# A change to a kernel

A Trainium2 kernel in raw Bass. Each change is traced through the code before it is run; then its result is given, and at the end why.

## The inputs

From the reference program:

~~~python
D_MODEL = 1024
BATCH = 1
SEQ = 512
DEPTH = 2
CTX_LEN = 256
GRID_W = 64
HEAD_DIM = 64
N_MIXERS = 4
GROUP_WIDTH = D_MODEL // N_MIXERS
GROUP_HEADS = GROUP_WIDTH // HEAD_DIM
Q_BLOCK = 128
MLA_NOPE = HEAD_DIM
MLA_ROPE = HEAD_DIM // 2
MLA_V = HEAD_DIM
MLA_KV_RANK = D_MODEL // 8
SWA_KV_HEADS = GROUP_HEADS // 2
SWA_WINDOW = 128
SWA_BLOCK = 128
NA_KH = 8
NA_KW = 16
NA_QB_W = 16
NA_KB_W = NA_QB_W + NA_KW
RET_CHUNK = 128
PEER_HEADS = 8
PEER_NKEYS = 128
PEER_EXPERTS = PEER_NKEYS * PEER_NKEYS
PEER_TOPK = 16
PEER_DKEY = 256
PEER_TOKEN_BLOCK = 128
ADA_CHUNKS = 6
ROPE_BASE = 10000.0
EPS = 1e-6
NEG_INF = -1e30
IN_SPLITS = (
    GROUP_HEADS * (MLA_NOPE + MLA_ROPE),
    MLA_KV_RANK,
    MLA_ROPE,
    GROUP_HEADS * HEAD_DIM,
    SWA_KV_HEADS * HEAD_DIM,
    SWA_KV_HEADS * HEAD_DIM,
    GROUP_WIDTH,
    GROUP_WIDTH,
    GROUP_WIDTH,
    GROUP_WIDTH,
    GROUP_WIDTH,
    GROUP_WIDTH,
    GROUP_WIDTH,
    GROUP_WIDTH,
)
def setup_inputs(seed: int = 0) -> dict:
    key = jax.random.key(seed)
    ks = jax.random.split(key, 26)
    f32 = jnp.float32
    L, D, H = DEPTH, D_MODEL, GROUP_HEADS
    nrm = lambda k, shape, s: jax.random.normal(k, shape, f32) * s
    gain = lambda k, shape: 1.0 + 0.02 * jax.random.normal(k, shape, f32)
    decay0 = jnp.asarray(np.log(2.0 ** (5 + np.arange(H)) - 1.0), f32)
    return {
        "x": nrm(ks[0], (BATCH, SEQ, D), 1.0),
        "c": nrm(ks[1], (BATCH, D), 1.0),
        "ctx": nrm(ks[2], (BATCH, CTX_LEN, D), 1.0),
        "c_ctx": nrm(ks[3], (D,), 1.0),
        "ada_w": nrm(ks[4], (L, D, ADA_CHUNKS * D), 0.5 * D ** -0.5),
        "ada_b": nrm(ks[5], (L, ADA_CHUNKS * D), 0.01),
        "norm_mix_g": gain(ks[6], (L, D)),
        "w_in": nrm(ks[7], (L, D, IN_WIDTH), D ** -0.5),
        "mla_kv_norm_g": gain(ks[8], (L, MLA_KV_RANK)),
        "mla_w_ukv": nrm(ks[9], (L, MLA_KV_RANK, H * (MLA_NOPE + MLA_V)), MLA_KV_RANK ** -0.5),
        "swa_sink": nrm(ks[10], (L, H), 0.5),
        "na_rpb": nrm(ks[11], (L, H, 2 * NA_KH - 1, 2 * NA_KW - 1), 0.1),
        "ret_decay_f": decay0 + nrm(ks[12], (L, H), 0.1),
        "ret_decay_b": decay0 + nrm(ks[13], (L, H), 0.1),
        "ret_gn_f": gain(ks[14], (L, GROUP_WIDTH)),
        "ret_gn_b": gain(ks[15], (L, GROUP_WIDTH)),
        "mix_beta": gain(ks[16], (L, D)),
        "w_out": nrm(ks[17], (L, D, D), D ** -0.5),
        "norm_ffn_g": gain(ks[18], (L, D)),
        "peer_wq": nrm(ks[19], (L, D, PEER_HEADS * PEER_DKEY), D ** -0.5),
        "peer_k1": nrm(ks[20], (L, PEER_NKEYS, PEER_DKEY // 2), (PEER_DKEY // 2) ** -0.5),
        "peer_k2": nrm(ks[21], (L, PEER_NKEYS, PEER_DKEY // 2), (PEER_DKEY // 2) ** -0.5),
        "peer_u": nrm(ks[22], (L, PEER_EXPERTS, D), D ** -0.5),
        "peer_v": nrm(ks[23], (L, PEER_EXPERTS, D), 0.5),
        "final_norm_g": gain(ks[24], (D,)),
    }
def setup_inputs(seed=0):
    import zlib
    import numpy as np
    out = dict(_drawn_inputs(seed))
    spreads = {}
    factors = {'ada_b': 2.798,
     'norm_mix_g': 4.054,
     'mla_kv_norm_g': 8.0,
     'swa_sink': 8.0,
     'na_rpb': 8.0,
     'ret_gn_f': 7.492,
     'ret_gn_b': 7.307,
     'mix_beta': 5.813,
     'norm_ffn_g': 24.704,
     'final_norm_g': 8.216}
    for name, (base, spread) in spreads.items():
        noise = np.random.default_rng([zlib.crc32(name.encode()), seed]).standard_normal(out[name].shape)
        drawn = base * np.exp(spread * noise) if base else spread * noise
        out[name] = jnp.asarray(drawn.astype(out[name].dtype))
    for name, factor in factors.items():
        out[name] = (out[name] * factor).astype(out[name].dtype)
    return out
~~~

## The kernel

This version passes the check below. Parts that the changes do not touch are left out, as marked.

~~~python
from contextlib import ExitStack
import numpy as np
import concourse.bass as bass
from concourse import mybir
F32 = mybir.dt.float32
U32 = mybir.dt.uint32
ALU = mybir.AluOpType
ACT = mybir.ActivationFunctionType
AX = mybir.AxisListType.X
P = 128
D = 1024
KD = D // P
# ... lines 13 to 16 left out
TOK = NCTX + NLAT
# ... lines 18 to 32 left out
MOD_ORDER = ("mla", "swa", "na")
MOD_PAIRS = {"mla": (0, 1, 3, 4, 6, 7, 9, 10), "swa": (0, 2, 4, 6, 8, 10), "na": (0, 2, 4, 6, 8, 10)}
MOD_KINDS = {"mla": (0, MOD_FIRST, 8), "swa": (1, 0, 6), "na": (1, 6, 6)}
# ... lines 36 to 86 left out
        both = np.stack([np.cos(ang), np.sin(ang)], 1).astype(np.float32)
# ... lines 88 to 108 left out
def attention_items(kind, layer):
    items = []
    for t in range(CT if layer == LAYERS - 1 else 0, TILES):
        for h in range(HEADS):
            if t < CT:
                spans = [(0, NCTX)]
            elif kind == "mla":
# ... lines 116 to 180 left out
def att_base(kind, layer):
    per = [HEADS * TILES, HEADS * (TILES - CT)]
    return 3 * per[0] * layer + ("mla", "swa", "na").index(kind) * per[layer]
# ... lines 184 to 187 left out
def build(nc, a, out):
    ctx = ExitStack()
    with ctx:
# ... lines 191 to 198 left out
        hT = sb("hT", [P, KD, TOK])
        yT = sb("yT", [P, KD, TOK])
        wring = sb("wring", [P, WRING, GROUP_K, CH])
        ident = sb("ident", [P, P])
# ... lines 203 to 218 left out
        ps = ctx.enter_context(nc.psum_tensor("ps", [P, 8, 512], F32))
# ... lines 220 to 270 left out
        dgs = view(99 * K, [DGRING, HD]); gtab = view(95 * K, [4, NCTX]); final_gain = hT[:, 0:4, 0:NCTX]
# ... lines 272 to 291 left out
        def _(sp):
# ... lines 293 to 313 left out
            sp.dma_start(ident[:, :], a["c_ident"]).then_inc(S("id_in"), 16)
# ... lines 315 to 357 left out
        def _(pe):
# ... lines 359 to 387 left out
            hT_or_y = [hT]
            for L in range(LAYERS):
# ... lines 390 to 440 left out
                def norm_transposes(tag, tiles, rows):
                    for i, t in list(enumerate(tiles))[AHEAD_TILES if L else 0:]:
# ... lines 443 to 445 left out
                        for k in range(KD):
                            m = pe.transpose(ps[:, 2 * (i % 2) + k // 4, (k % 4) * P:(k % 4 + 1) * P],
                                             rows(i, t)[:, k * P:(k + 1) * P], ident[:, :])
# ... lines 449 to 452 left out
                for k in range(KD):
                    pe.matmul(ps[0:32, 6, :], wkr[:, k, :], hT[:, k, 0:CH], start=(k == 0), stop=(k == KD - 1))
                for k in range(KD):
                    m = pe.matmul(ps[0:32, 7, 0:TOK - CH], wkr[:, k, :], hT[:, k, CH:TOK], start=(k == 0), stop=(k == KD - 1))
                m.then_inc(S("kr"), 1)
                def turn_kr():
                    pe.wait_ge(S("krx"), B("krx", L) + 1)
                    for t in range(TILES):
                        m = pe.transpose(ps[:, 7, TOK - CH + t * 32:TOK - CH + (t + 1) * 32], kr_cols[:, t * P:(t + 1) * P], ident[0:32, 0:32])
                    m.then_inc(S("krp"), 1)
                rows_chunk(L, range(TILES), S("c0"), turn_kr, ctx_from=384)
                pe.wait_ge(S("kre"), B("kre", L) + 1)
                def turn_latent_and_queries():
                    pe.wait_ge(S("ckn"), B("ckn", L) + TILES)
                    for t in range(TILES):
                        m = pe.transpose(ps[:, 6 + t // 4, (t % 4) * P:(t % 4 + 1) * P], ckv[:, t, :], ident[:, :])
                    m.then_inc(S("ckt"), 1)
                    pe.wait_ge(S("cke"), B("cke", L) + 1)
                    for t in range(lo, TILES):
                        pe.wait_ge(S("c0r"), B("c0r", L) + t - lo + 1)
                        if t >= CT:
                            pe.wait_ge(S("rope"), B("rope", L) + t - CT + 1)
                        if t >= lo + 2:
                            pe.wait_ge(S("qe"), B("qe", L) + t - lo - 1)
                        for h in range(HEADS):
                            m = pe.transpose(ps[0:MLA_QK, 6 + t % 2, h * P:(h + 1) * P],
                                             qrow[:, t, h * MLA_QK:(h + 1) * MLA_QK], ident[:, :])
                        m.then_inc(S("qt"), 1)
                    pe.wait_ge(S("qe"), B("qe", L) + TILES - lo)
                    pe.wait_ge(S("krr"), B("krr", L) + 1)
                    for t in range(TILES):
                        m = pe.transpose(ps[0:MLA_QK, 6 + t // 4, (t % 4) * P:(t % 4 + 1) * P], krrow[:, t, :], ident[:, :])
                    m.then_inc(S("krt"), 1)
                def c0_out(t):
                    pe.wait_ge(S("ckr"), B("ckr", L) + t + 1)
                    if t >= lo:
                        pe.wait_ge(S("c0r"), B("c0r", L) + t - lo + 1)
                rows_chunk(L, range(TILES), S("c1"), turn_latent_and_queries, ctx_from=GW, free=c0_out)
                pe.wait_ge(S("kte"), B("kte", L) + 1)
                for t in range(TILES):
                    pe.wait_ge(S("c1r"), B("c1r", L) + t + 1)
                    if t >= CT:
                        pe.wait_ge(S("rop2"), B("rop2", L) + t - CT + 1)
                    if t >= 2:
                        pe.wait_ge(S("sqe"), B("sqe", L) + t - 1)
                    for b in range(2 if t >= lo else 0):
                        pe.transpose(ps[:, 6 + t % 2, b * P:(b + 1) * P],
                                     prow[:, t % 3, b * P:(b + 1) * P],
                                     ident[:, :])
                    pe.transpose(ps[:, 6 + t % 2, 2 * P:3 * P], prow[:, t % 3, GW:GW + P],
                                 ident[:, :]).then_inc(S("sqt"), 1)
                for h in range(HEADS):
                    if h >= 2:
                        pe.wait_ge(S("kne"), B("kne", L) + h - 1)
                    b = 2 * (h % 2)
                    pe.matmul(ps[0:HD, b, :], wukv[:, h * P:h * P + HD], ckvT[:, 0:512], start=True, stop=True)
                    pe.matmul(ps[0:HD, b + 1, 0:256], wukv[:, h * P:h * P + HD], ckvT[:, 512:768],
                              start=True, stop=True).then_inc(S("kn"), 1)
                wv = wukv[:, :].rearrange("p (h e) -> p h e", e=P)[:, :, HD:P]
                for t in range(TILES):
                    if t >= 2:
                        pe.wait_ge(S("vme"), B("vme", L) + t - 1)
                    pe.matmul(ps[:, 4 + t % 2, 0:GW], ckvT[:, t * P:(t + 1) * P], wv,
                              start=True, stop=True).then_inc(S("vmm"), 1)
                pe.wait_ge(S("vme"), B("vme", L) + TILES)
                pe.wait_ge(S("kne"), B("kne", L) + HEADS)
                pe.wait_ge(S("sqe"), B("sqe", L) + TILES)
                def attention(kind):
                    ab = att_base(kind, L)
                    items = attention_items(kind, L)
                    N = len(items)
                    if kind == "mla":
                        pe.wait_ge(S("krc"), B("krc", L) + 1)
                    def ops(t, h):
                        if kind == "mla":
                            return qm[0:MLA_QK, h, :], km[0:MLA_QK, h, :]
                        r0 = HD * (h // 2) if kind == "swa" else HD * (h % 2)
                        b = h % 2 if kind == "swa" else h // 2
                        q, k = (sq, sk) if kind == "swa" else (nq, nk)
                        return q[r0:r0 + HD, b, :], k[r0:r0 + HD, 0 if kind == "swa" else b, :]
                    def scores(i):
                        t, h, spans = items[i]
                        if i >= 2:
                            pe.wait_ge(S("a_exp"), ab + i - 1)
                        q, k = ops(t, h)
                        q = q[:, t * P:(t + 1) * P]
                        at = 0
                        for first, w in spans:
                            done = 0
                            while done < w:
                                c = min(w - done, 512 - at % 512)
                                m = pe.matmul(ps[:, 2 * (i % 2) + at // 512, at % 512:at % 512 + c], q,
                                              k[:, first + done:first + done + c], start=True, stop=True)
                                done += c
                                at += c
                        m.then_inc(S("a_s"), 1)
                    def turn(i):
                        w = width(items[i][2])
                        pe.wait_ge(S("a_no"), ab + i + 1)
                        if i >= 1:
                            pe.wait_ge(S("a_pt"), ab + i)
                        for b in range(w // P):
                            m = pe.transpose(ps[:, 4 + b // 4, (b % 4) * P:(b % 4 + 1) * P],
                                             pr3[:, i % 3, b * P:(b + 1) * P], ident[:, :])
                        m.then_inc(S("a_t"), 1)
                    def value_rows(i):
                        t, h, spans = items[i]
                        rows = []
                        for first, w in spans:
                            if kind == "na" and first:
                                strip = CT + (first - NCTX) // HD
                                rows += [vn[:, strip, h * HD:(h + 1) * HD], vn[:, strip + 2, h * HD:(h + 1) * HD]]
                                continue
                            for tt in range(first // P, (first + w) // P):
                                if kind == "mla":
                                    rows.append(vm[:, tt, h * HD:(h + 1) * HD])
                                elif kind == "swa":
                                    rows.append(vs[:, tt, (h // 2) * HD:(h // 2 + 1) * HD])
                                else:
                                    rows.append(vn[:, tt, h * HD:(h + 1) * HD])
                        return rows
                    def values(p):
                        pe.wait_ge(S("a_pt"), ab + 2 * p + 2)
                        if p >= 1:
                            pe.wait_ge(S("a_ye"), ab // 2 + p)
                        both = value_rows(2 * p), value_rows(2 * p + 1)
                        last = len(both[0]) - 1
                        for b in range(last + 1):
                            for e in range(2):
                                m = pe.matmul(ps[HD * e:HD * e + HD, 7, 0:P], both[e][b], pT4[:, (2 * p + e) % 4, b * P:(b + 1) * P],
                                              start=(b == 0), stop=(b == last))
                        m.then_inc(S("a_o"), 1)
                    for i in range(N + 4):
                        if i < N:
                            scores(i)
                        if 2 <= i <= N + 1:
                            turn(i - 2)
                        p = i // 2 - 2
                        if i >= 4 and i % 2 == 0:
                            values(p)
                            if L < LAST and p in MOD_PAIRS[kind]:
                                late_parts(kind, MOD_PAIRS[kind].index(p))
                            if L < LAST and p - 1 == MOD_PAIRS[kind][-1]:
                                late_sum(kind)
                    pe.wait_ge(S("a_ye"), ab // 2 + N // 2)
                    if L < LAST:
                        pe.wait_ge(S("brow"), MOD_ORDER.index(kind) + 1)
                attention("mla")
                attention("swa")
                for b in range(4):
                    if b % 2 == 0:
                        g = take(1)
                    for k in range(KD):
                        m = pe.matmul(ps[:, b, :], by_columns(g)[:, k, b % 2 * P:(b % 2 + 1) * P], hT[:, k, NCTX:TOK], start=(k == 0), stop=(k == KD - 1))
                    for k in range(KD if lo == 0 or b >= 2 else 0):
                        m = pe.matmul(ps[:, 4 + b, 0:NCTX], by_columns(g)[:, k, b % 2 * P:(b % 2 + 1) * P],
                                      hT[:, k, 0:NCTX], start=(k == 0), stop=(k == KD - 1))
                    m.then_inc(S("c2"), 1)
                pe.wait_ge(S("c2e"), B("c2e", L) + 4)
                for b in range(4):
                    if b % 2 == 0:
                        g = take(1)
                    for k in range(KD):
                        m = pe.matmul(ps[:, b, :], by_columns(g)[:, k, b % 2 * P:(b % 2 + 1) * P], hT[:, k, NCTX:TOK], start=(k == 0), stop=(k == KD - 1))
                    for k in range(KD if lo == 0 or b < 2 else 0):
                        m = pe.matmul(ps[:, 4 + b, 0:NCTX], by_columns(g)[:, k, b % 2 * P:(b % 2 + 1) * P],
                                      hT[:, k, 0:NCTX], start=(k == 0), stop=(k == KD - 1))
                    m.then_inc(S("c3"), 1)
                pe.wait_ge(S("c3e"), B("c3e", L) + 4)
                for v in range(9):
                    if v >= 2:
                        pe.wait_ge(S("vne"), B("vne", L) + v - 1)
                    first = v * P if v < CT else NCTX + HD * (v - CT)
                    for b in range(2):
                        m = pe.transpose(ps[:, 6 + v % 2, b * P:(b + 1) * P], pr[:, b, first:first + P], ident[:, :])
                    m.then_inc(S("vnt"), 1)
                pe.wait_ge(S("vne"), B("vne", L) + 9)
                attention("na")
                rows_chunk(L, made_late(L), S("c4"))
                def turn_keys():
                    if L:
                        pe.wait_ge(S("gt"), B("gt", L) + 16 * 3)
                    pe.wait_ge(S("c4e"), B("c4e", L) + len(made_late(L)))
                    for t in range(TILES):
                        if t >= 2:
                            pe.wait_ge(S("rke"), B("rke", L) + t - 1)
                        for b in range(2):
                            m = pe.transpose(ps[:, 6 + t % 2, b * P:(b + 1) * P], rkr[:, t, b * P:(b + 1) * P], ident[:, :])
                        m.then_inc(S("rkt"), 1)
                tiles = list(range(lo, TILES))
                n = len(tiles)
                late = made_late(L)
                rows_chunk(L, late, S("c5"), turn_keys, free=lambda t: pe.wait_ge(S("c4e"), B("c4e", L) + t - late[0] + 1))
                pe.wait_ge(S("rke"), B("rke", L) + TILES)
                for t in range(TILES):
                    pe.wait_ge(S("kd"), B("kd", L) + t + 1)
                    if t >= lo:
                        pe.wait_ge(S("c5e"), B("c5e", L) + t - lo + 1)
                    for b in range(2):
                        for d in range(2):
                            m = pe.matmul(ps[:, t, (2 * b + d) * P:(2 * b + d + 1) * P], kd[:, t, d, b * P:(b + 1) * P],
                                          rv[:, t, b * P:(b + 1) * P], start=True, stop=True)
                    m.then_inc(S("u"), 1)
                pe.wait_ge(S("st"), B("st", L) + 1)
                pe.wait_ge(S("qd"), B("qd", L) + 4)
                def turn_out(j):
                    pe.wait_ge(S("ry"), B("ry", L) + j + 1)
                    if j >= 2:
                        pe.wait_ge(S("rye"), B("rye", L) + j - 1)
                    for b in range(2):
                        m = pe.transpose(ps[:, 6 + j % 2, b * P:(b + 1) * P], on[:, j % 3, b * P:(b + 1) * P], ident[:, :])
                    m.then_inc(S("ryt"), 1)
                for i in range(n + 1):
                    if i < n:
                        t = tiles[i]
                        if i >= 2:
                            pe.wait_ge(S("pfb"), B("pfb", L) + i - 1)
                        for h in range(HEADS):
# ... lines 671 to 699 left out
                hT_or_y[0] = hT
                first, rest = groups(L)
                early = rows_early(L)
                def turn_row(i):
# ... lines 704 to 707 left out
                    for k in range(KD):
                        m = pe.transpose(ps[:, b + k // 4, (k % 4) * P:(k % 4 + 1) * P], h2[:, tiles[i], k * P:(k + 1) * P], ident[:, :])
                    m.then_inc(S("n_ht"), 1)
                def first_query(j):
                    if j >= 2:
                        pe.wait_ge(S("nqe"), B("nqe", L) + j - 1)
                    for k in range(KD):
                        m = pe.matmul(ps[:, 4 + j % 2, 0:P], by_columns(wq_early[j // 2])[:, k, j % 2 * P:(j % 2 + 1) * P],
                                      hT[:, k, lo * P:(lo + 1) * P], start=(k == 0), stop=(k == KD - 1))
# ... lines 717 to 740 left out
                def query(group, n_, j, k):
                    c0, N, at = group[0] * P, len(group) * P, later_cols(n_, j)
# ... lines 743 to 749 left out
                    m = pe.matmul(ps[:, 4 + j % 2, at:N], by_columns(wq[0])[:, k, j % 2 * P:(j % 2 + 1) * P], hT[:, k, c0 + at:c0 + N],
# ... lines 751 to 771 left out
                def next_row(t):
# ... lines 773 to 775 left out
                    for k in range(KD):
                        m = pe.transpose(ps[:, 4 + 2 * (t % 2) + k // 4, (k % 4) * P:(k % 4 + 1) * P], nrow[:, t % 2, k * P:(k + 1) * P], ident[:, :])
                    m.then_inc(S("n_ht"), 1)
                wa = [None]
                def next_product(n_, k):
# ... lines 781 to 789 left out
                    m = pe.matmul(ps[:, 4 + n_ % 4, :], hT[:, k, t * P:(t + 1) * P], wsl(wa[0], k, 0, CH), start=(k == 0), stop=(k == KD - 1))
# ... lines 791 to 834 left out
        def _(act):
# ... lines 836 to 844 left out
            for L in range(LAYERS):
# ... lines 846 to 914 left out
                def norm(tag, tiles):
                    for i, t in list(enumerate(tiles))[AHEAD_TILES if L else 0:]:
                        act.wait_ge(S("n_ht"), nb_(tag, L) + i + 1)
                        b = 2 * (i % 2)
                        nc.scalar.activation(hT[:, :, t * P:(t + 1) * P],
# ... lines 920 to 970 left out
                def attention(kind):
                    ab = att_base(kind, L)
                    items = attention_items(kind, L)
                    N = len(items)
                    def y_out(p):
                        act.wait_ge(S("a_o"), ab // 2 + p + 1)
                        t = items[2 * p][0]
                        kb = {"mla": 0, "swa": 2, "na": 4}[kind] + p % 2
# ... lines 979 to 985 left out
                    for i in range(N + 4):
                        if i < N:
# ... lines 988 to 994 left out
                            nc.scalar.activation(pr3[:, i % 3, 0:w], ps[:, 2 * (i % 2):2 * (i % 2) + 2, :].rearrange("p a b -> p (a b)")[:, 0:w],
                                                 ACT.Exp, scale=MLA_SCALE if kind == "mla" else 1.0,
                                                 bias=att[:, 1, c:c + 1], accum_out=att[:, 2, c:c + 1]).then_inc(S("a_exp"), 1)
                        if 1 <= i <= N:
# ... lines 999 to 1009 left out
                attention("mla")
# ... lines 1011 to 1086 left out
                def row_out(i):
                    t, b = tiles[i], 2 * (i % 2) if i else 6
                    act.wait_ge(S("n_ht"), nb_(1, L) + i + 1)
                    nc.scalar.activation(hT[:, :, t * P:(t + 1) * P], ps[:, b:b + 2, :].rearrange("p a (k q) -> p (a k) q", q=P), ACT.Copy).then_inc(S("n_hT"), 1)
# ... lines 1091 to 1096 left out
                def query_out(group, n_, j):
                    N, at = len(group) * P, later_cols(n_, j)
# ... lines 1099 to 1101 left out
                    nc.scalar.activation(qTb[:, j % 2, at:N], ps[:, 4 + j % 2, at:N], ACT.Copy).then_inc(S("fqe"), 1)
# ... lines 1103 to 1155 left out
                def expert_gelus(i, ahead):
                    with_rest = rest and i == len(first) - 1
                    for q in range(SLOTS // BATCH):
# ... lines 1159 to 1188 left out
                        if not ahead and L < LAST:
# ... lines 1190 to 1192 left out
                            for t in range(AHEAD_TILES):
# ... lines 1194 to 1198 left out
                                if q == next_norm_at(t) + 3:
                                    act.wait_ge(S("n_ht"), nb_(0, L + 1) + t + 1)
                                    b = 4 + 2 * (t % 2)
                                    nc.scalar.activation(hT[:, :, t * P:(t + 1) * P], ps[:, b:b + 2, :].rearrange("p a (k q) -> p (a k) q", q=P), ACT.Copy).then_inc(S("n_hT"), 1)
# ... lines 1203 to 1213 left out
        def _(v):
# ... lines 1215 to 1225 left out
            v.tensor_copy(bias_to[:, 0:MOD_MOST], ident[:, 0:MOD_MOST])
            v.tensor_copy(bias_to[:, MOD_MOST:2 * MOD_MOST], ident[:, 0:MOD_MOST])
            for s in range(2):
                m = v.reduce_sum(picks[:, MOD_MOST * s:MOD_MOST * (s + 1)],
                                 ident[:, :].rearrange("p (j c e) -> p e c j", j=GROUP_K, e=2)[:, s, 0:MOD_MOST, :], AX)
# ... lines 1231 to 1247 left out
            for L in range(LAYERS):
# ... lines 1249 to 1312 left out
                def attention(kind):
                    ab = att_base(kind, L)
                    items = attention_items(kind, L)
                    N = len(items)
                    for i in range(N + 2):
                        if i < N:
# ... lines 1319 to 1335 left out
                            else:
                                v.tensor_scalar(att[:, 1, c:c + 1], att[:, 0, c:c + 1], -MLA_SCALE if kind == "mla" else -1.0, None, ALU.mult).then_inc(S("a_nm"), 1)
                        if 1 <= i <= N:
# ... lines 1339 to 1352 left out
                attention("mla")
# ... lines 1354 to 1492 left out
                def scores_in(group, n_, j):
                    N, at = len(group) * P, later_cols(n_, j)
# ... lines 1495 to 1497 left out
                    v.tensor_copy(stage[:, j % 2, at:N], ps[:, 6 + j % 2, at:N]).then_inc(S("fse"), 1)
# ... lines 1499 to 1506 left out
                link(v.tensor_tensor(ident2, ident[:, 0:HD], ident[:, HD:P], ALU.add))
# ... lines 1508 to 1697 left out
    both = np.stack([x["ret_decay_f"], x["ret_decay_b"]], 2).reshape(L, 2, 2, 2)
# ... lines 1699 to 1718 left out
~~~

## The check

Each version is built for the chip and then run in the instruction-level simulator with its race detector on. The run must end, and the outputs must be finite and agree with the reference within bounds. A version can fail by a data race, a semaphore race, a deadlock, NaN or inf, wrong values, a read of memory that it has not written, or a refusal by the build. The simulator fills memory that was never written with NaN and refuses most reads of bytes that still belong to an earlier tile.

## Change 1, to the kernel above

~~~diff
--- before.py
+++ after.py
@@ -582,9 +582,13 @@
                                 m = pe.matmul(ps[HD * e:HD * e + HD, 7, 0:P], both[e][b], pT4[:, (2 * p + e) % 4, b * P:(b + 1) * P],
                                               start=(b == 0), stop=(b == last))
                         m.then_inc(S("a_o"), 1)
+                    def keep_busy():
+                        pe.matmul(ps[:, 7, 2 * P:4 * P], ident[:, :], hT[:, 0, 0:2 * P], start=True, stop=True)
                     for i in range(N + 4):
                         if i < N:
                             scores(i)
+                        if kind != "mla" and i < N:
+                            keep_busy()
                         if 2 <= i <= N + 1:
                             turn(i - 2)
                         p = i // 2 - 2
~~~

### Trace

1. The diff, in order.
   - Hunk 1a defines `keep_busy()`: one PE matmul into `ps[:, 7, 2 * P:4 * P]`, which is bank 7, columns 256 to 511, 128 partitions. Stationary operand `ident[:, :]`, moving operand `hT[:, 0, 0:2 * P]`, `start=True, stop=True`, no increment.
   - Hunk 1b calls it after `scores(i)` when `kind != "mla"` and i < N, so in the swa and na passes of both layers.

2. Is the operand shape legal? K = 128, M = 128, N = 256 fp32 columns, 1024 bytes in bank 7 (bytes 1024 to 2047). Output is 128 partitions by 256 columns, inside one bank. Both inputs are in SBUF and are float32 as in the neighbouring matmuls. Nothing is refused here.

3. Are the inputs written? `ident` arrives under `id_in` at the start, and many transposes have used it on PE by then. `hT[:, 0, 0:256]` holds the two context tiles. `pe.matmul(ps[0:32, 6, :], wkr[:, k, :], hT[:, k, 0:CH]...)` reads the same bytes earlier in the same layer. They are therefore written. `final_gain = hT[:, 0:4, 0:NCTX]` aliases them. The line that loads it is left out, so its order against the last layer's passes cannot be settled.

4. Does the new write damage the value sums? `values(p)` writes `ps[HD * e:HD * e + HD, 7, 0:P]`, columns 0 to 127, and its groups open and stop inside one call. `keep_busy` runs between calls, and PE matmuls complete in program order. Its `start=True` clears bank 7's written bits but leaves data in place, as the Trainium skill's PSUM page states. The next `values` starts with its own `start=(b == 0)`. The finite sums survive on PE's side. The target of `late_parts` is left out; a group held open in bank 7 would already be cleared by `values`.

5. Who else touches bank 7 in these passes? `values(p)` ends with `m.then_inc(S("a_o"), 1)`. ACT's `y_out(p)` begins with `act.wait_ge(S("a_o"), ab // 2 + p + 1)` and signals `a_ye` on completion, by the wait PE keeps. The body's copy is left out, but the output exists only in bank 7, and PE's `pe.wait_ge(S("a_ye"), ab // 2 + p)` protects exactly that bank before the next `values`. `keep_busy` has no `a_ye` wait of its own.

6. Trips by hand, swa, layer 0: N = 4 * 6 = 24.
   - i = 0: `scores(0)` and `keep_busy`. The mla pass ended with `pe.wait_ge(S("a_ye"), ab // 2 + N // 2)`, so bank 7 is drained.
   - i = 2, 3: turns 0 and 1; no `values` yet.
   - i = 4: `scores(4)` after `a_exp` >= ab + 3, then `keep_busy`, `turn(2)`, `values(0)`, and `a_o` reaches ab/2 + 1. ACT may now read bank 7.
   - i = 5: `scores(5)` waits `a_exp` >= ab + 4, meaning exp of item 3, then `keep_busy` writes bank 7. No wait names `a_ye` ab/2 + 1.
   - i = 6: `scores(6)`, `keep_busy`, `turn(4)`, and only then `values(1)` waits `a_ye` >= ab/2 + 1.

7. Could `a_exp` >= ab + 4 imply `y_out(0)` indirectly? That needs `y_out(0)` before exp(3) in ACT's queue. ACT's call sits in the left-out part of its loop, but the loop is `for i in range(N + 4)`. Exp stops at N - 1 = 23, while the extra trips run to 27. The last pair, p = 11, has `values` at PE trip 26, so `y_out` lies at ACT trips about 2p + 4 or 2p + 5. For p = 0 that is trip 4 or 5, after exp(3). The wait does not cover it.

8. A middle trip, p = 5: `values(5)` at i = 14. `keep_busy` at 15 waits only for exp(13). At the last calls, i = 23 follows `values(8)` at i = 20 by three trips and `values(9)` at 22 by one; the latter is unprotected in the same way. The last layer has N = 16 and no `late_parts`, so after an even pair the gap is shorter still. The same holds for na.

9. Do disjoint columns rescue it? Columns 0 to 127 and 256 to 511 do not overlap in bytes. The Trainium skill's PSUM page says collisions go by bank and 32-partition quadrant, even for disjoint columns, for a TensorE write against a ScalarE read. All four quadrants are shared.

10. Weighing: operands, values, space and semaphore counts hold; no wait or increment was added, so no cycle arises. The open fault is PE's write to bank 7 unordered with ACT's read of it in swa, from trip 5. The forecast is a PSUM bank conflict, with some doubt left over whether the detector reports disjoint columns.

Verdict before the run: it fails with a data race (chance of passing: 20 in 100).

### Result

The version failed with a data race.

~~~text
PsumBankConflict: PSUM bank conflict (core 0): Activation READ(ps) and the earlier PE WRITE(ps) both use PSUM bank 7, partitions 0-31, and nothing orders them: the earlier instruction is PE instruction #646 and engine Activation is only synchronized with PE instructions through #641.
Prior Instruction I-1163 :  PE Matmult out=[dt.float32@ps_set+3840:[[4096, 128], [1, 256]]] in=[dt.float32@hT_set:[[6144, 128], [1, 256]], dt.float32@ident_set:[[128, 128], [1, 128]]] start_tensor_calc=True stop_tensor_calc=True tile_size=(128, 128) tile_position=(0, 0) 
Current Instruction I-10976 : ACT Activation wait:S[a_o]>=13 out=[dt.float32@yT_set+1536:[[6144, 128], [1, 128]]] in=[dt.float32@ps_set+3584:[[4096, 128], [1, 128]], 0, dt.float32@beta_set+2:[[8, 128], [1, 1]], 0] func=ActivationFunctionType.Copy  update:S[a_ye]++1
~~~

## Trying a fix

Steps 5 to 9 found this: a_o>=13 is swa pair 0 after mla's 12 pairs, and ps_set+3584 and +3840 are both bank 7. The filler needs a bank already free: bank 4 under turn's own a_pt count. Its context operand, open in step 3, moves to latents.

~~~diff
--- before.py
+++ after.py
@@ -583,11 +583,13 @@
                                               start=(b == 0), stop=(b == last))
                         m.then_inc(S("a_o"), 1)
-                    def keep_busy():
-                        pe.matmul(ps[:, 7, 2 * P:4 * P], ident[:, :], hT[:, 0, 0:2 * P], start=True, stop=True)
+                    def keep_busy(i):
+                        if i >= 3:
+                            pe.wait_ge(S("a_pt"), ab + i - 2)
+                        pe.matmul(ps[:, 4, 0:2 * P], ident[:, :], hT[:, 0, NCTX:NCTX + 2 * P], start=True, stop=True)
                     for i in range(N + 4):
                         if i < N:
                             scores(i)
                         if kind != "mla" and i < N:
-                            keep_busy()
+                            keep_busy(i)
                         if 2 <= i <= N + 1:
                             turn(i - 2)
~~~

At trip i the filler waits until item i - 3 has left banks 4 and 5, the same count that turn(i - 2) needs next. The following transposes overwrite it before a_t is raised, so no reader meets it. Earlier passes drain bank 4. The count adds no cycle. Latent columns avoid the final_gain alias. Small doubt remains over left-out users of bank 4 or hT. Chance of passing: 88 in 100.

The patched version passed the check.

The run confirms that bank 4, under the `a_pt` count, orders the filler; it was not run on a chip. The patch cures the fault. PE now waits for `a_pt` before the filler, which cannot cover that wait. The message did not call for the move of the operand to latents, and no run tested it alone. A wait on `a_ye` before the bank 7 write would also order it, but holds PE for ACT's read. Whether that wait closes a cycle depends on where ACT's loop calls `y_out`, which is left out, and it was not run.

## Why change 1 failed

The rule comes from the Trainium skill's PSUM page: two engines must not use one bank and quadrant at once, even in disjoint columns. Before the change, `values` was the printed bank 7 writer in these passes, and its `a_ye` wait protected ACT's read. The page measured overlapping TensorE writes and ScalarE reads: status 1004 and mostly wrong read data. A chip run would be exposed whenever the two overlap; not run.

The trace in hindsight. The forecast before the first run was right. Steps 6 and 9 decided it.

Step 7 placed `y_out` at "about 2p + 4 or 2p + 5", a guess over left-out lines; the message confirms the missing order, not the trip. Step 3 left the `final_gain` alias open, and it stays open: the failing run shows nothing of it, and the patched version no longer reads the context columns in the filler. The doubt in step 10 over disjoint columns is settled by the message: the detector reports them. Step 4 left the bank used by `late_parts` open; the patched version no longer writes bank 7 from the filler, so its run does not test that.

To carry over. When a scratch matmul is added to a PSUM bank, find every other engine that reads or writes the same bank and quadrants, and the order that keeps its access and PE's write apart; free columns in the same bank and quadrant do not replace it.
